# A change to a kernel

A Trainium2 kernel in raw Bass. Each change is traced through the code before it is run; then its result is given, and at the end why.

## The inputs

From the reference program:

~~~python
D_MODEL = 1024
BATCH = 1
SEQ = 512
DEPTH = 1
POOL_WIDTH = D_MODEL // 2
POOL_WINDOWS = (2, 4, 8, 16)
N_POOL_GROUPS = len(POOL_WINDOWS)
POOL_GROUP = POOL_WIDTH // N_POOL_GROUPS
HEAD_DIM = 64
N_HEADS = (D_MODEL // 2) // HEAD_DIM
N_KV = 2
HEADS_PER_KV = N_HEADS // N_KV
Q_WIDTH = N_HEADS * HEAD_DIM
KV_WIDTH = N_KV * HEAD_DIM
CMP_STRIDE = 16
CMP_BLOCK = 2 * CMP_STRIDE
CMP_HIDDEN = 4 * HEAD_DIM
SLC_BLOCK = 64
N_SELECT = 16
WINDOW = 512
Q_BLOCK = SLC_BLOCK
ALIBI_MAX = 8.0
MIX_SIZES = (POOL_WIDTH, Q_WIDTH, KV_WIDTH, KV_WIDTH, KV_WIDTH, KV_WIDTH, KV_WIDTH, KV_WIDTH, 3 * N_HEADS, 2 * D_MODEL)
MIX_IN = sum(MIX_SIZES)
V_SLOTS = (3, 5, 7)
D_FF = 2816
ALPHA = (2.0 * DEPTH) ** 0.25
BETA = (8.0 * DEPTH) ** -0.25
LN_EPS = 1e-5
NEG = -1e30
FORCE = 1e9
kernel_name = 'hybrid_pool_nsa_macaron_block'
~~~

The reference program's inputs, by name, type and shape:

~~~text
x: float32 [1, 512, 1024]
c: float32 [1, 1024]
ln_in_g: float32 [1024]
ln_in_b: float32 [1024]
w_ada: float32 [1, 1024, 9216]
b_ada: float32 [1, 9216]
ffn1_w_in: float32 [1, 1024, 5632]
ffn1_w_out: float32 [1, 2816, 1024]
ln1_g: float32 [1, 1024]
ln1_b: float32 [1, 1024]
w_mix_in: float32 [1, 1024, 3864]
pool_w: float32 [1, 4, 128, 128]
pool_scale: float32 [1, 512]
cmp_pos_k: float32 [1, 32, 64]
cmp_k_w1: float32 [1, 2048, 256]
cmp_k_w2: float32 [1, 256, 64]
cmp_pos_v: float32 [1, 32, 64]
cmp_v_w1: float32 [1, 2048, 256]
cmp_v_w2: float32 [1, 256, 64]
w_branch_a: float32 [1, 512, 1024]
w_branch_b: float32 [1, 512, 1024]
w_mix_out: float32 [1, 1024, 1024]
ln2_g: float32 [1, 1024]
ln2_b: float32 [1, 1024]
ffn2_w_in: float32 [1, 1024, 5632]
ffn2_w_out: float32 [1, 2816, 1024]
ln3_g: float32 [1, 1024]
ln3_b: float32 [1, 1024]
~~~

## The kernel

This version passes the check below. Parts that the changes do not touch are left out, as marked.

~~~python
import math
from contextlib import ExitStack
import numpy as np
import concourse.bass as bass
from concourse import mybir
F32 = mybir.dt.float32
F32R = mybir.dt.float32r
ALU = mybir.AluOpType
ACT = mybir.ActivationFunctionType
AX = mybir.AxisListType
P = 128
D = 1024
T = 512
KT = D // P
TT = T // P
F = 2816
FT = F // P
HEADS, HEAD = 8, 64
GROUPS = 2
HPG = HEADS // GROUPS
STRIDE = 16
N_CMP = T // STRIDE - 1
# ... lines 23 to 27 left out
NEG = -1e30
EPS = 1e-5
ALPHA = 2.0 ** 0.25
# ... lines 31 to 44 left out
C_BADA, C_LNG, C_LNB, C_PSCALE, C_C = 0, 72, 104, 136, 140
N_COLS = 148
LNS = 4
P_OFF = [0, 128, 384, 768]
P_LEN = 1280
# ... lines 50 to 56 stand in the diff
O_HHI = O_X + 4 * KT * T
O_HLO = O_HHI + 4 * KT * T
O_RAW = O_HLO + 4 * KT * T
# ... lines 60 to 62 left out
O_ACC = O_ADARAW + 3 * 2048
O_SCR = O_ACC + 3 * 4096
O_REGION = O_SCR + 4 * 2048
O_CONST = O_REGION + 2 * FT * 4 * T
# ... lines 67 to 73 stand in the diff
            return nc.alloc_sbuf_tensor_at(name, shape, dt, offset=offset)
        ctx.enter_context(nc.sbuf_tensor("whole", [P, 53200], F32))
        X = at("X", [P, KT, T], O_X)
        h_hi = at("h_hi", [P, KT, T], O_HHI, F32R)
        h_lo = at("h_lo", [P, KT, T], O_HLO, F32R)
# ... lines 79 to 81 left out
        ada_raw = at("ada_raw", [P, 3, 512], O_ADARAW)
        acc = at("acc", [P, 3, 1024], O_ACC)
        scr = at("scr", [P, 4, T], O_SCR)
# ... lines 85 to 91 stand in the diff
        V = at("V", [P, 2, TT, P], R + 12288)
        vT = at("vT", [P, 2, T], R + 16384)
        w1v = at("w1v", [P, PAIRS, 256], R)
# ... lines 95 to 119 left out
        ident = at("ident", [P, P], o)
        ones = at("ones", [P, P], o + 512)
        VC = at("VC", [P, P], o + 1024)
        colv = at("colv", [P, N_COLS], o + 1536)
        ada = at("ada", [P, 72], o + 2144)
        mod = at("mod", [P, 6, 8], o + 2432)
        cact = at("cact", [P, 8], o + 2624)
# ... lines 127 to 131 left out
        colp = at("colp", [P, 24], o + 4480)
        assert o + 4576 <= 229344
        psum = ctx.enter_context(nc.psum_tensor("psum", [P, 8, T], F32))
        def bank(n, w=T):
            return psum[:, n, 0:w]
        def sem(name):
            return ctx.enter_context(nc.semaphore(name))
        raw_landed = [sem(f"raw_landed{i}") for i in range(2)]
        ada_landed = [sem(f"ada_landed{i}") for i in range(3)]
        ada0_landed = [sem(f"ada0_landed{i}") for i in range(KT)]
# ... lines 142 to 147 left out
        split_done = sem("split_done")
        panels_used = sem("panels_used")
# ... lines 150 to 152 left out
        ada_acc_start = sem("ada_acc_start")
        ada_cols = sem("ada_cols")
        ada_taken = sem("ada_taken")
# ... lines 156 to 158 left out
        q_added = sem("q_added")
        sq_done = sem("sq_done")
        stats_ready = sem("stats_ready")
# ... lines 162 to 168 stand in the diff
        std_done = sem("std_done")
        mod_ready = sem("mod_ready")
        scaled = sem("scaled")
        xhat_done = sem("xhat_done")
        h_made = sem("h_made")
        h_hi_done = sem("h_hi_done")
        h_split = sem("h_split")
        x_scaled = sem("x_scaled")
        z_done = sem("z_done")
        tanh_done = sem("tanh_done")
        gated = sem("gated")
        hidden_made = sem("hidden_made")
        act_hi_done = sem("act_hi_done")
        act_split = sem("act_split")
        kv_blocks = sem("kv_blocks")
        act_evac = sem("act_evac")
# ... lines 185 to 225 left out
        N_ADA = {1: 6, "mix": 6, 2: 2}
# ... lines 227 to 236 left out
        def _(sp):
            def panel(p, src, width=1024, slot=None):
                need(sp, split_done, p - 1)
                sp.dma_start(raw[:, slot, 0:width], src).then_inc(raw_landed[slot], 16)
            def ada_unit(phase, step, q):
                u = ADA_BASE[phase] + N_ADA[phase] * step + q
                need(sp, ada_used, u - (2 if N_ADA[phase] == 6 else 1))
                col = (ADA_CHUNK[phase] + q // 2) * 1024 + (q % 2) * 512
                sp.dma_start(ada_raw[:, q % 3, :], ada_w[step, :, col:col + 512]).then_inc(
# ... lines 246 to 264 stand in the diff
                    step(it, False)
                ob = base + IN_PANELS
                with sp.Fori(0, 2) as it:
                    for m4 in range(4):
                        off = 0
                        for j, kn in enumerate(OUT_SPLIT):
                            i = 3 * m4 + j
                            panel(ob + 12 * it + i,
                                  ffn_out[n - 1, 4 * it + m4, :, off * P:(off + kn) * P],
                                  width=kn * P, slot=i % 2)
                            off += kn
# ... lines 276 to 285 stand in the diff
                p = B_MIX + i
                if name == "poolw":
                    panel(p, pool_w[:, :], width=512, slot=p % 2)
                else:
                    panel(p, mix_w[k8, :, :], slot=p % 2)
# ... lines 291 to 298 left out
            for i in range(3 * KT):
                branch_panel(i + 2)
                for q in range(2 * (i % 3), 2 * (i % 3) + 2):
                    ada_unit("mix", i // 3, q)
            for m in range(KT):
# ... lines 304 to 311 stand in the diff
        def _(gp):
            gp.memset(ones[:, :], 1.0).then_inc(memset_done, 1)
            def split(p, slot):
                gp.wait_ge(split_hi, p + 1)
                gp.tensor_tensor(w_lo[:, slot, :], raw[:, slot % 2, :], w_hi[:, slot, :].bitcast(F32),
                                 ALU.subtract).then_inc(split_done, 1)
            def splits(start, end):
# ... lines 319 to 321 left out
                with gp.Fori(head, tail) as it:
                    for slot in range(4):
                        split(4 * it + slot, slot)
                for p in range(4 * tail, end):
# ... lines 326 to 342 stand in the diff
                ws = slice(kk * P, (kk + 1) * P)
                pe.matmul(o_, w_hi[:, wslot, ws], xh, start=first, stop=False)
                pe.matmul(o_, w_hi[:, wslot, ws], xl, start=False, stop=False)
                return pe.matmul(o_, w_lo[:, wslot, ws], xh, start=False, stop=last)
            def panel_over_h(p, wslot, b, h_wait=None):
                pe.wait_ge(split_done, p + 1)
                for k in range(KT):
                    if h_wait is not None:
# ... lines 351 to 364 stand in the diff
                    for t in range(TT):
                        ins = pe.transpose(psum[:, 6 + i, t * P:(t + 1) * P],
                                           scr[:, i, t * P:(t + 1) * P], ident[:, :])
                    ins.then_inc(stats_ready, 1)
                for i in range(2):
                    pe.wait_ge(rows_made, 2 * L + i + 1)
# ... lines 371 to 403 stand in the diff
                                k += 1
                            ins.then_inc(panels_used, 1)
                out_tiles(0)
                out_tiles(1)
                pe.wait_ge(ada_taken, ada0 + N_ADA[n] // 2)
                norm_stats(1 if n == 1 else 3)
# ... lines 410 to 426 stand in the diff
                n = MIX8.index(name)
                b = n % 2
                if n in (2, 3):
                    pe.wait_ge(kv_blocks, 4 * (n - 1))
                if n > 3:
                    pe.wait_ge(act_evac, n - 3)
                p = pidx[name]
                panel_over_h(p, p % 4, b, h_wait)
# ... lines 435 to 464 left out
            pe.wait_ge(act_evac, MIX8.index("gate") - 1)
# ... lines 466 to 471 left out
            pe.wait_ge(act_evac, MIX8.index("q3") - 1)
# ... lines 473 to 561 left out
            for m in range(KT):
# ... lines 563 to 574 left out
                pe.wait_ge(split_done, p + 1)
# ... lines 576 to 579 left out
                for k in range(4):
                    ins = product(bank(b + 3), p % 4, 4 + k, o_hi[:, k, :], o_lo[:, k, :], k == 0, k == 3)
                ins.then_inc(panels_used, 1)
            pe.wait_ge(br_mixed, KT)
            pe.wait_ge(ada_used, ADA_BASE["mix"] + 8 * N_ADA["mix"])
# ... lines 585 to 591 stand in the diff
                for k in range(KT):
                    if m == 0:
                        pe.wait_ge(br_split, k + 1)
# ... lines 595 to 601 stand in the diff
        def _(act):
            chain = [0]
            def link(ins):
                chain[0] += 1
                ins.then_inc(act_chain, 1)
                act.wait_ge(act_chain, chain[0])
            def split(p, slot, filled):
                act.wait_ge(raw_landed[slot % 2], 16 * filled)
                need(act, panels_used, p - 3)
                act.activation(w_hi[:, slot, :], raw[:, slot % 2, :], ACT.Copy).then_inc(split_hi, 1)
            todo = [0]
            def split_before(used):
                while todo[0] < min(used + 3, N_PANELS):
                    p = todo[0]
                    split(p, p % 4, p // 2 + 1)
                    todo[0] += 1
            def wait_used(used):
                split_before(used)
                act.wait_ge(panels_used, used)
            def square(L, m):
# ... lines 622 to 624 left out
                else:
                    act.wait_ge(z_done, 8 * (L - 1) + m + 1)
                if m >= 2:
                    act.wait_ge(q_added, 7 * L + max(m - 2, 1))
                act.activation(scr[:, 2 + m % 2, :], X[:, m, :], ACT.Square).then_inc(sq_done, 1)
# ... lines 630 to 671 stand in the diff
                act.wait_ge(hidden_made, cb + FT)
                act.activation(act_hi[:, FT - 1, :], scr[:, (FT - 1) % 2, :], ACT.Copy).then_inc(act_hi_done, 1)
            act.dma_start(colv[:, :], cols[:, :]).then_inc(cols_landed, 16)
            act.dma_start(ident[:, :], ident_in[:, :]).then_inc(const_landed, 16)
# ... lines 676 to 679 left out
            act.activation(cact[:, :], colv[:, C_C:C_C + 8], ACT.Tanh, scale=0.5).then_inc(c_tanh, 1)
# ... lines 681 to 689 left out
            act.wait_ge(panels_used, B_MIX)
# ... lines 691 to 696 left out
            def taken(name):
                return B_MIX + MIX.index(name) + 1
            def k8_bank(name):
                return MIX8.index(name) % 2
            for g in range(4):
                wait_used(taken(f"u{g}"))
# ... lines 703 to 706 left out
                act.activation(pads[:, g % 2, 16:528], bank(k8_bank(f"u{g}")), ACT.Copy).then_inc(act_evac, 1)
                if g >= 1:
                    act.wait_ge(pool_delta, g + 1)
                    act.activation(pool_hi[:, g - 1, :], pads[:, 2 + (g - 1) % 2, 16:528],
# ... lines 711 to 724 stand in the diff
                wait_used(taken(f"q{j}"))
                act.activation(qT[:, j, :], bank(k8_bank(f"q{j}")), ACT.Copy, scale=HEAD ** -0.5).then_inc(act_evac, 1)
            act.wait_ge(cmp_shifted, 1)
            act.activation(Pc[:, :, :, 0:N_CMP], Pc[:, :, :, 0:N_CMP], ACT.Exp).then_inc(cmp_exp, 1)
            for br, name in enumerate(("kslc", "kwin")):
                wait_used(taken(name))
                act.activation(kT[:, br, :], bank(k8_bank(name)), ACT.Copy).then_inc(act_evac, 1)
            for g in range(4):
                act.wait_ge(pool_mixed, g + 1) if g < 3 else wait_used(taken("poolw"))
                act.activation(pool_hi[:, g, :], bank(4 + g % 2), ACT.Copy,
                               scale=colv[:, C_PSCALE + g:C_PSCALE + g + 1]).then_inc(poolout_hi, 1)
            for v, name in enumerate(("vslc", "vwin")):
                wait_used(taken(name))
                act.activation(vT[:, v, :], bank(k8_bank(name)), ACT.Copy).then_inc(act_evac, 1)
# ... lines 739 to 745 left out
            def take_turned(u):
                if u >= 2:
                    act.wait_ge(o_made, u - 1)
                for gi in (0, 2):
# ... lines 750 to 752 left out
                    act.activation(PT[:, u % 2, off:off + w], bank(PT_BANK[gi], w), ACT.Copy).then_inc(turned_act, 1)
            def take_head(h):
                j, g = h % HPG, h // HPG
                act.wait_ge(o_made, 2 * h + 2)
                act.activation(o_hi[64 * g:64 * g + 64, j, :], psum[64 * g:64 * g + 64, 6 + h % 2, :],
                               ACT.Copy).then_inc(o_hi_done, 1)
# ... lines 759 to 766 left out
            for m in range(KT):
                b = 4 * (m % 2)
                for q in range(2):
# ... lines 770 to 772 left out
                    act.activation(tab[:, m % 2, q, :], bank(b + q), ACT.Tanh, scale=0.5).then_inc(br_tanh, 1)
                act.wait_ge(br_mixed, m + 1)
                act.activation(mixed_hi[:, m, :], tab[:, m % 2, 0, :], ACT.Copy).then_inc(br_hi, 1)
# ... lines 776 to 787 left out
        def _(dve):
            chain = [0]
            def link(ins):
                chain[0] += 1
                ins.then_inc(dve_chain, 1)
                dve.wait_ge(dve_chain, chain[0])
# ... lines 794 to 806 left out
            def squares(L, m):
# ... lines 808 to 813 left out
                dve.tensor_tensor(scr[:, 1, :], a, scr[:, 2 + m % 2, :], ALU.add).then_inc(q_added, 1)
            def modulation(b, chunk):
# ... lines 816 to 819 left out
                dve.tensor_tensor(ada[:, 8 * chunk:8 * chunk + 8], colp[:, 0:8],
                                  colv[:, C_BADA + 8 * chunk:C_BADA + 8 * chunk + 8],
                                  ALU.add).then_inc(ada_taken, 1)
            def norm_columns(L):
                g = colv[:, C_LNG + 8 * L:C_LNG + 8 * L + 8]
                b = colv[:, C_LNB + 8 * L:C_LNB + 8 * L + 8]
                if L < 3:
                    sh = ada[:, 24 * L:24 * L + 8]
                    sc = ada[:, 24 * L + 8:24 * L + 16]
                    link(dve.tensor_scalar(mod[:, 5, :], sc, 1.0, None, ALU.add))
                    dve.tensor_tensor(mod[:, 0, :], mod[:, 5, :], g, ALU.mult)
                    link(dve.tensor_tensor(mod[:, 1, :], mod[:, 5, :], b, ALU.mult))
                    dve.tensor_scalar(mod[:, 2, :], g, ALPHA, None, ALU.mult)
                    dve.tensor_scalar(mod[:, 3, :], b, ALPHA, None, ALU.mult)
                    dve.tensor_tensor(mod[:, 1, :], mod[:, 1, :], sh, ALU.add).then_inc(mod_ready, 1)
                else:
                    dve.tensor_scalar(mod[:, 2, :], g, 1.0, None, ALU.mult)
                    dve.tensor_scalar(mod[:, 3, :], b, 1.0, None, ALU.mult).then_inc(mod_ready, 1)
            def norm(L):
# ... lines 839 to 848 left out
                dve.tensor_scalar(st[:, 3, :], st[:, 3, :], 0.0, EPS, ALU.max, ALU.add).then_inc(var_done, 1)
# ... lines 850 to 856 left out
                for i, row in enumerate((5, 7)):
                    if i:
                        dve.wait_ge(stats_small, L + 1)
                    dve.tensor_tensor(scr[:, i, :].rearrange("p (t c) -> p t c", c=P),
                                      ident[:, :].rearrange("p (o c) -> p o c", o=1).broadcast_to([P, TT, P]),
# ... lines 862 to 876 stand in the diff
                dve.wait_ge(ada_landed[q % 3], 16 * ada_slot_count(phase, step, q))
                a = acc[:, q // 2, (q % 2) * 512:(q % 2) * 512 + 512]
                if isinstance(step, int):
                    sc = cact[:, step:step + 1]
                else:
                    sc = cact[:, bass.ds(step, 1)]
                if isinstance(step, int) and step == 0:
                    dve.tensor_scalar(a, ada_raw[:, q % 3, :], sc, None, ALU.mult).then_inc(ada_used, 1)
                else:
                    dve.wait_ge(ada_used, u - N_ADA[phase] + 1)
                    dve.scalar_tensor_tensor(a, ada_raw[:, q % 3, :], sc, a, ALU.mult, ALU.add).then_inc(ada_used, 1)
            def feed_forward(n):
                base, cb = in_base(n), chunk_base(n)
                def lo(c, b):
                    dve.wait_ge(act_hi_done, cb + c + 1)
                    if isinstance(c, int):
                        hi, lo_ = act_hi[:, c, :], act_lo[:, c, :]
                    else:
# ... lines 895 to 917 stand in the diff
                    chunk(it, 0, False)
                    chunk(it, 1, False)
# ... lines 920 to 926 stand in the diff
                        modulation(6, gate_chunk + m)
                    if m == 0:
                        dve.wait_ge(ada_taken, cols0 + 1)
                        link(dve.tensor_scalar(mod[:, 4, :], ada[:, 8 * gate_chunk:8 * gate_chunk + 8], factor,
                                               None, ALU.mult))
                    if m == 3:
                        dve.wait_ge(ada_taken, cols0 + chunks)
                        dve.wait_ge(x_scaled, 8 * L)
                        norm_columns(L)
                    dve.wait_ge(panels_used, used(m))
                    dve.wait_ge(x_scaled, 8 * (L - 1) + m + 1)
                    dve.scalar_tensor_tensor(X[:, m, :], bank(4 + m % 2), mod[:, 4, m:m + 1], X[:, m, :],
                                             ALU.mult, ALU.add).then_inc(z_done, 1)
                    if m >= 1:
                        squares(L, m - 1)
                    sums(L, m)
                squares(L, KT - 1)
# ... lines 944 to 975 stand in the diff
            norm(1)
            norm_tiles(1)
            def taken(name):
                return B_MIX + MIX.index(name) + 1
            dve.wait_ge(h_split, 16)
# ... lines 981 to 984 left out
            for kv, name in enumerate(("kc", "vc")):
                dve.wait_ge(panels_used, taken(name))
# ... lines 987 to 996 left out
            for g, w in enumerate(WINDOWS):
                dve.wait_ge(act_evac, g + 1)
# ... lines 999 to 1003 left out
                step = 2
# ... lines 1005 to 1014 left out
                dve.tensor_tensor(s[:, 16:32], head, u[:, 16:32], ALU.subtract).then_inc(pool_delta, 1)
                if g >= 1:
                    dve.wait_ge(pool_hi_done, g)
                    dve.tensor_tensor(pool_lo[:, g - 1, :], pads[:, 2 + (g - 1) % 2, 16:528],
                                      pool_hi[:, g - 1, :].bitcast(F32), ALU.subtract).then_inc(pool_split, 1)
            dve.wait_ge(pool_hi_done, 4)
            dve.tensor_tensor(pool_lo[:, 3, :], pads[:, 3, 16:528],
                              pool_hi[:, 3, :].bitcast(F32), ALU.subtract).then_inc(pool_split, 1)
# ... lines 1023 to 1029 left out
            dve.scalar_tensor_tensor(scr[0:CROWS, 0, :], sq, 1.0, hb, ALU.add, ALU.mult).then_inc(cmp_act, 1)
# ... lines 1031 to 1134 left out
            for m in range(KT):
# ... lines 1136 to 1139 left out
                for q in range(2):
                    dve.wait_ge(br_tanh, 2 * m + q + 1)
                    dve.scalar_tensor_tensor(tab[:, m % 2, q, :], tab[:, m % 2, q, :], 1.0, bank(b + 2 + q),
                                             ALU.add, ALU.mult).then_inc(br_gated, 1)
                dve.wait_ge(br_gated, 2 * m + 2)
                dve.tensor_tensor(tab[:, m % 2, 0, :], tab[:, m % 2, 0, :], tab[:, m % 2, 1, :],
                                  ALU.add).then_inc(br_mixed, 1)
# ... lines 1147 to 1155 left out
def _tiles(w):
    K, N = w.shape
    return np.ascontiguousarray(w.reshape(K // P, P, N // P, P).transpose(2, 1, 0, 3)).reshape(N // P, P, K)
def _constants():
# ... lines 1160 to 1163 left out
    end = np.arange(N_CMP) * STRIDE + 2 * STRIDE - 1
    d = t[:, None] - end[None, :]
    slopes = 2.0 ** -np.arange(1.0, HEADS + 1)
    cb = np.where(d[:, None, :] < 0, NEG, -slopes[None, :, None] * d[:, None, :]).astype(np.float32)
    cb = cb.reshape(TT, P, HEADS, N_CMP).transpose(1, 0, 2, 3)
# ... lines 1169 to 1174 left out
def _mixer_columns():
    q0, kv0, g0 = 512, 1024, 1792
    br0 = g0 + 24
    at = {f"u{g}": np.arange(P) + P * g for g in range(4)}
# ... lines 1179 to 1181 left out
        at[n] = np.arange(P) + kv0 + P * i
# ... lines 1183 to 1187 left out
def kernel(**inputs):
# ... lines 1189 to 1193 left out
    arrays = {}
    arrays["xT"] = np.ascontiguousarray(a["x"][0].T.reshape(KT, P, T).transpose(1, 0, 2))
    arrays["cols"] = np.ascontiguousarray(np.concatenate(
        [column(a["b_ada"][0])] + [column(v) for v in (a["ln_in_g"], a["ln1_g"][0], a["ln2_g"][0], a["ln3_g"][0],
# ... lines 1198 to 1205 stand in the diff
    padded = np.concatenate([a["w_mix_in"][0], np.zeros((D, 1), np.float32)], axis=1)
    arrays["mix_w"] = _tiles(padded[:, cols])
    arrays["pool_w"] = np.ascontiguousarray(a["pool_w"][0].transpose(1, 0, 2)).reshape(P, 4 * P)
    heads = np.concatenate([np.concatenate([np.arange(64) + 64 * j, np.arange(64) + 64 * (4 + j)]) for j in range(4)])
    arrays["branch_w"] = np.concatenate([_tiles(a["w_branch_a"][0]), _tiles(a["w_branch_b"][0][heads])], axis=2)
    arrays["mixout_w"] = _tiles(a["w_mix_out"][0])
    arrays["w1"] = np.stack([a[n][0].reshape(PAIRS, P, 256).transpose(1, 0, 2) for n in ("cmp_k_w1", "cmp_v_w1")])
    arrays["w2"] = np.ascontiguousarray(
        np.stack([a[n][0].reshape(HID_T, P, HEAD) for n in ("cmp_k_w2", "cmp_v_w2")]).transpose(2, 0, 1, 3))
    arrays["pos"] = np.ascontiguousarray(
        np.stack([a[n][0].reshape(PAIRS, P).T for n in ("cmp_pos_k", "cmp_pos_v")], axis=1))
    arrays.update(_constants())
    nc = _bacc.Bacc("TRN2", target_bir_lowering=False, num_devices=1)
    ins = {}
    for name in arrays:
# ... lines 1221 to 1227 stand in the diff
    return np.ascontiguousarray(got.reshape(D, T).T).reshape(1, T, D)
~~~

## The check

Each version is built for the chip and then run in the instruction-level simulator with its race detector on. The run must end, and the outputs must be finite and agree with the reference within bounds. A version can fail by a data race, a semaphore race, a deadlock, NaN or inf, wrong values, a read of memory that it has not written, or a refusal by the build. The simulator fills memory that was never written with NaN and refuses most reads of bytes that still belong to an earlier tile.

## Change 1, to the kernel above

~~~diff
--- before.py
+++ after.py
@@ -50,7 +50,10 @@
 PT_OFF = [0, 512, 896, 1152]
 PT_GROUPS = [[0], [1], [2, 3]]
 PT_BANK = [4, 5, 0]
-ADA_DIRECT = 3
+FIRST = 6
+FIRST_PANELS = [[0, 1], [], [2], [], [3], [4], [5], [6]]
+POOL_NORM = 5
+LAST_ORDER = [0, 1, 5, 2, 3, 6, 4, 7]
 UNITS = [(h, br) for h in range(HEADS) for br in range(2)]
 SBUF_BASE = 16512
 O_X = SBUF_BASE
@@ -67,7 +70,7 @@
 def need(eng, sem, value):
     if not isinstance(value, int) or value > 0:
         eng.wait_ge(sem, value)
-def build(nc, xT, cols, ada_w, ffn_in, ffn_out, mix_w, pool_w, branch_w, mixout_w,
+def build(nc, xT, cols, ada_w, ada1, ffn_in, ffn_out, mix_w, pool_w, branch_w, mixout_w,
           w1, w2, pos, ident_in, dist_in, cbias_in, cmask_in, icnt_in, out):
     with ExitStack() as ctx:
         def at(name, shape, offset, dt=F32):
@@ -85,7 +88,8 @@
         hbuf = at("hbuf", [P, KT, T], O_REGION + 20480)
         act_hi = at("act_hi", [P, FT, T], O_REGION, F32R)
         act_lo = at("act_lo", [P, FT, T], O_REGION + FT * 2048, F32R)
-        ada_start = at("ada_start", [P, KT, 2048], O_REGION)
+        ada_first = [at(f"ada_first{k}", [P, KT, 2 * P], O_REGION + (8192 * k if k < 2 else 20480 + 8192 * k))
+                     for k in range(KT)]
         R = O_REGION
         qT = at("qT", [P, 4, T], R)
         kT = at("kT", [P, 2, T], R + 8192)
@@ -162,7 +166,14 @@
         stats_small = sem("stats_small")
         rows_made = sem("rows_made")
         rows_ready = sem("rows_ready")
-        ada_direct = sem("ada_direct")
+        rows_copied = sem("rows_copied")
+        first_step = sem("first_step")
+        first_acc = sem("first_acc")
+        first_cols = sem("first_cols")
+        first_summed = sem("first_summed")
+        first_mod = sem("first_mod")
+        xhat_pool = sem("xhat_pool")
+        pool_scaled = sem("pool_scaled")
         cmp_turned = sem("cmp_turned")
         cmp_hidden_T = sem("cmp_hidden_T")
         var_done = sem("var_done")
@@ -246,19 +257,20 @@
                     ada_landed[q % 3], 16)
             def feed_forward(n):
                 base = in_base(n)
-                def step(it, with_ada, with_panels=True):
+                def step(it, with_ada, started=0):
                     for j in range(4):
                         c = 2 * it + 2 + j // 2
-                        if with_panels:
+                        if j >= started:
                             panel(base + 4 * it + 4 + j, ffn_in[n - 1, c, j % 2, :, :], slot=j % 2)
                         if with_ada:
                             per = N_ADA[n]
                             for q in ([0, 1], [2], [3, 4], [5])[j]:
                                 if q < per:
                                     ada_unit(n, it, q)
-                for j in range(2 if n == 1 else 0, 4):
-                    panel(base + j, ffn_in[n - 1, j // 2, j % 2, :, :], slot=j % 2)
-                step(0, True)
+                if n == 2:
+                    for j in range(4):
+                        panel(base + j, ffn_in[n - 1, j // 2, j % 2, :, :], slot=j % 2)
+                step(0, True, 3 if n == 1 else 0)
                 with sp.Fori(1, KT) as it:
                     step(it, True)
                 with sp.Fori(KT, FT // 2 - 1) as it:
@@ -276,10 +288,10 @@
             for i in range(4):
                 sp.dma_start(X[:, 2 * i:2 * i + 2, :], xT[:, 2 * i:2 * i + 2, :]).then_inc(
                     x_landed[i], 16)
-            for j in range(2):
-                panel(j, ffn_in[0, 0, j, :, :], slot=j)
             for k in range(KT):
-                sp.dma_start(ada_start[:, k, :], ada_w[k, :, 0:2048]).then_inc(ada0_landed[k], 16)
+                for p in FIRST_PANELS[k]:
+                    panel(p, ffn_in[0, p // 2, p % 2, :, :], slot=p % 2)
+                sp.dma_start(ada_first[k][:, :, :], ada1[k, :, :, :]).then_inc(ada0_landed[k], 16)
             feed_forward(1)
             k8 = 0
             for i, name in enumerate(MIX):
@@ -304,8 +316,8 @@
                 p = B_MIXOUT + m
                 panel(p, mixout_w[m, :, :], slot=p % 2)
             feed_forward(2)
-            for m in range(KT):
-                sp.wait_ge(x_scaled, 8 * 3 + m + 1)
+            for i, m in enumerate(LAST_ORDER):
+                sp.wait_ge(x_scaled, 8 * 3 + i + 1)
                 sp.dma_start(out[m, :, :], X[:, m, :]).then_inc(out_stored, 16)
             sp.wait_ge(out_stored, 16 * KT)
         @block.gpsimd
@@ -326,17 +338,24 @@
                     split(p, p % 4)
             start = 0
             for L, end in enumerate((B_FFN1, B_MIX, B_FFN2)):
-                if end:
+                if L:
                     splits(start, end + 3)
-                else:
-                    for p in range(3):
-                        split(p, p)
-                start = end + 3
+                start = end + 3 if L else FIRST + 1
                 for m in range(KT):
+                    if L == 0:
+                        for p in FIRST_PANELS[m]:
+                            split(p, p % 4)
                     gp.wait_ge(h_hi_done, 8 * L + m + 1)
                     gp.tensor_tensor(h_lo[:, m, :], hbuf[:, m, :], h_hi[:, m, :].bitcast(F32),
                                      ALU.subtract).then_inc(h_split, 1)
             splits(start, N_PANELS)
+            gp.wait_ge(z_done, 8 * 3)
+            for m in range(POOL_NORM, KT):
+                gp.wait_ge(rows_copied, 2 * 1 + 1)
+                gp.tensor_tensor(X[:, m, :], X[:, m, :], scr[:, 2, :], ALU.mult).then_inc(pool_scaled, 1)
+                gp.wait_ge(rows_copied, 2 * 1 + 2)
+                gp.wait_ge(pool_scaled, m - POOL_NORM + 1)
+                gp.tensor_tensor(X[:, m, :], X[:, m, :], scr[:, 3, :], ALU.subtract).then_inc(xhat_pool, 1)
         @block.tensor
         def _(pe):
             def product(o_, wslot, kk, xh, xl, first, last):
@@ -351,14 +370,22 @@
                         pe.wait_ge(h_split, h_wait + k + 1)
                     ins = product(bank(b), wslot, k, h_hi[:, k, :], h_lo[:, k, :], k == 0, k == KT - 1)
                 ins.then_inc(panels_used, 1)
-            def turn_modulation(s, b, count, taken=None):
-                if taken is not None:
-                    pe.wait_ge(ada_taken, taken)
+            def turn_modulation(s, b, taken):
+                need(pe, ada_taken, taken)
                 for m in range(8):
                     ins = pe.transpose(psum[:, b + m // 4, (m % 4) * P:(m % 4) * P + P],
                                        acc[:, s, m * P:(m + 1) * P], ident[:, :])
-                if count:
-                    ins.then_inc(ada_cols, 1)
+                ins.then_inc(ada_cols, 1)
+            def turn_first(k):
+                pe.wait_ge(first_acc, 2 * (k + 1))
+                if k == 0:
+                    pe.wait_ge(rows_copied, 2)
+                if k >= 2:
+                    pe.wait_ge(first_summed, k - 1)
+                for q in range(4):
+                    ins = pe.transpose(psum[:, 6 + k % 2, q * P:(q + 1) * P],
+                                       acc[:, k % 2, q * P:(q + 1) * P], ident[:, :])
+                ins.then_inc(first_cols, 1)
             def norm_stats(L):
                 for i, added in enumerate((s_added, q_added)):
                     pe.wait_ge(added, 7 * (L + 1))
@@ -371,33 +398,46 @@
                     pe.matmul(bank(6 + i), ones[:, :], scr[:, i, :], start=True, stop=True).then_inc(rows_ready, 1)
             def feed_forward(n):
                 base, cb = in_base(n), chunk_base(n)
-                def chunk(it, c2, first=False):
+                def chunk(it, c2, b):
                     c = 2 * it + c2
-                    need(pe, hidden_made, cb + c - 1)
+                    need(pe, hidden_made, cb + c - 1 if b == 2 * c2 else 0)
                     for gu in range(2):
-                        panel_over_h(base + 2 * c + gu, 2 * c2 + gu, 2 * c2 + gu,
-                                     (0 if n == 1 else 16) if first and gu == 0 else None)
-                chunk(0, 0, True)
-                chunk(0, 1)
-                with pe.Fori(1, FT // 2) as it:
-                    chunk(it, 0)
-                    chunk(it, 1)
+                        panel_over_h(base + 2 * c + gu, 2 * c2 + gu, b + gu)
+                h0 = 0 if n == 1 else 16
+                if n == 1:
+                    turn_first(0)
+                for i in range(FIRST * KT):
+                    k, m = divmod(i, FIRST)
+                    if m == 0:
+                        if n == 1 and k + 1 < KT:
+                            turn_first(k + 1)
+                        pe.wait_ge(h_split, h0 + k + 1)
+                    if i % 8 == 0:
+                        pe.wait_ge(split_done, base + i // 8 + 1)
+                    ins = product(bank(m), (i // 8) % 4, i % 8, h_hi[:, k, :], h_lo[:, k, :], k == 0, k == KT - 1)
+                    if i % 8 == 7:
+                        ins.then_inc(panels_used, 1)
+                chunk(1, 1, 6)
+                with pe.Fori(2, FT // 2) as it:
+                    chunk(it, 0, 0)
+                    chunk(it, 1, 2)
                 ob = base + IN_PANELS
                 pe.wait_ge(ada_used, ADA_BASE[n] + 8 * N_ADA[n])
-                pe.wait_ge(act_split, cb + FT)
                 zb = 0 if n == 1 else 16
-                ada0 = 1 if n == 1 else 7
+                ada0 = 0 if n == 1 else 6
                 def out_tiles(it):
                     for m4 in range(4):
                         m = 4 * it + m4
                         if it == 0 and m4 < N_ADA[n] // 2:
-                            turn_modulation(m4, 6, True, ada0 + m4)
+                            turn_modulation(m4, 6, ada0 + m4)
                         if not isinstance(it, int) or m >= 2:
                             pe.wait_ge(z_done, zb + m - 1)
                         k = 0
                         for j, kn in enumerate(OUT_SPLIT):
                             i = 3 * m4 + j
                             pe.wait_ge(split_done, ob + 12 * it + i + 1)
+                            if it == 0 and m4 == 0:
+                                pe.wait_ge(act_split, cb + k + kn)
                             for kk in range(kn):
                                 ins = product(bank(4 + m4 % 2), i % 4, kk, act_hi[:, k, :],
                                               act_lo[:, k, :], k == 0, k == FT - 1)
@@ -410,17 +450,6 @@
             pe.wait_ge(memset_done, 1)
             pe.wait_ge(const_landed, 16 * 4)
             norm_stats(0)
-            for k in range(ADA_DIRECT):
-                pe.wait_ge(ada0_landed[k], 16)
-            pe.wait_ge(ada_acc_start, 1)
-            for c in range(16):
-                for k in range(ADA_DIRECT):
-                    ins = pe.matmul(psum[:, 5, c:c + 1], ada_start[:, k, c * P:(c + 1) * P], cact[:, k:k + 1],
-                                    start=(k == 0), stop=(k == ADA_DIRECT - 1))
-            ins.then_inc(ada_direct, 1)
-            pe.wait_ge(ada_acc_start, KT - ADA_DIRECT + 1)
-            turn_modulation(0, 0, False)
-            turn_modulation(1, 2, True)
             feed_forward(1)
             pidx = {name: B_MIX + i for i, name in enumerate(MIX)}
             def k8_panel(name, h_wait=None):
@@ -585,7 +614,7 @@
             for m in range(KT):
                 p = B_MIXOUT + m
                 if m < 3:
-                    turn_modulation(m, 6, True, 4 + m)
+                    turn_modulation(m, 6, 3 + m)
                 if m >= 2:
                     pe.wait_ge(z_done, 8 + m - 1)
                 pe.wait_ge(split_done, p + 1)
@@ -595,7 +624,7 @@
                     ins = product(bank(4 + m % 2), p % 4, k, mixed_hi[:, k, :], mixed_lo[:, k, :],
                                   k == 0, k == KT - 1)
                 ins.then_inc(panels_used, 1)
-            pe.wait_ge(ada_taken, 7)
+            pe.wait_ge(ada_taken, 6)
             norm_stats(2)
             feed_forward(2)
         @block.scalar
@@ -630,42 +659,66 @@
             def norm(L):
                 act.wait_ge(var_done, L + 1)
                 act.activation(st[:, 4, :], st[:, 3, :], ACT.Sqrt).then_inc(std_done, 1)
-                if L == 0:
-                    split_before(0)
-                act.wait_ge(mod_ready, L + 1)
+                if L in (0, 3):
+                    for i in range(2):
+                        act.wait_ge(rows_ready, 2 * L + i + 1)
+                        act.activation(scr[:, 2 + i, :], bank(6 + i), ACT.Copy).then_inc(rows_copied, 1)
+                if L:
+                    act.wait_ge(mod_ready, L + 1)
                 if L < 3:
                     def make_h(m):
                         act.wait_ge(xhat_done, 8 * L + m + 1)
+                        if L == 0:
+                            act.wait_ge(first_mod, m + 1)
                         act.activation(hbuf[:, m, :], X[:, m, :], ACT.Identity,
                                        bias=mod[:, 1, m:m + 1], scale=mod[:, 0, m:m + 1]).then_inc(h_made, 1)
-                    make_h(0)
+                    if L:
+                        make_h(0)
                     for m in range(KT):
-                        if m + 1 < KT:
+                        if L == 0:
+                            for p in FIRST_PANELS[m]:
+                                split(p, p % 4, p // 2 + 1)
+                                todo[0] += 1
+                            make_h(m)
+                        elif m + 1 < KT:
                             make_h(m + 1)
                         act.wait_ge(h_made, 8 * L + m + 1)
                         act.activation(h_hi[:, m, :], hbuf[:, m, :], ACT.Copy).then_inc(h_hi_done, 1)
-                for m in range(KT):
-                    act.wait_ge(xhat_done, 8 * L + m + 1)
+                if L == 0:
+                    act.wait_ge(mod_ready, 1)
+                for m in range(KT) if L < 3 else LAST_ORDER:
+                    if L == 3 and m >= POOL_NORM:
+                        act.wait_ge(xhat_pool, m - POOL_NORM + 1)
+                    else:
+                        act.wait_ge(xhat_done, 8 * L + m + 1)
                     act.activation(X[:, m, :], X[:, m, :], ACT.Identity,
                                    bias=mod[:, 3, m:m + 1], scale=mod[:, 2, m:m + 1]).then_inc(x_scaled, 1)
             def feed_forward(n):
                 base, cb = in_base(n), chunk_base(n)
-                def chunk(it, c2):
+                def chunk(it, c2, b=None):
                     c = 2 * it + c2
                     if not (isinstance(c, int) and c == 0):
                         act.wait_ge(hidden_made, cb + c)
                         act.activation(act_hi[:, c - 1, :] if isinstance(c, int) else
                                        act_hi[:, bass.ds(c - 1, 1), :].rearrange("p o t -> p (o t)"),
                                        scr[:, 1 - c2, :], ACT.Copy).then_inc(act_hi_done, 1)
-                    split(base + 2 * c + 3, (2 * c2 + 3) % 4, base // 2 + c + 2)
-                    act.wait_ge(panels_used, base + 2 * c + 1)
+                    if b is None:
+                        split(base + 2 * c + 3, (2 * c2 + 3) % 4, base // 2 + c + 2)
+                        act.wait_ge(panels_used, base + 2 * c + 1)
                     need(act, act_split, cb + c - 1)
-                    act.activation(scr[:, c2, :], bank(2 * c2), ACT.Tanh, scale=0.5).then_inc(tanh_done, 1)
-                    split(base + 2 * c + 4, 2 * c2, base // 2 + c + 3)
-                assert todo[0] == base + 3
-                chunk(0, 0)
-                chunk(0, 1)
-                with act.Fori(1, FT // 2) as it:
+                    act.activation(scr[:, c2, :], bank(2 * c2 if b is None else b), ACT.Tanh,
+                                   scale=0.5).then_inc(tanh_done, 1)
+                    if b is None:
+                        split(base + 2 * c + 4, 2 * c2, base // 2 + c + 3)
+                wait_used(base + FIRST)
+                for c in range(FIRST // 2):
+                    chunk(c // 2, c % 2, 2 * c)
+                p = base + 9
+                split(p, p % 4, p // 2 + 1)
+                act.wait_ge(panels_used, base + 7)
+                chunk(1, 1, 6)
+                split(p + 1, (p + 1) % 4, (p + 1) // 2 + 1)
+                with act.Fori(2, FT // 2) as it:
                     chunk(it, 0)
                     chunk(it, 1)
                 todo[0] = base + IN_PANELS + 3
@@ -711,14 +764,14 @@
                                    ACT.Copy).then_inc(pool_hi_done, 1)
             act.wait_ge(pool_delta, 5)
             act.activation(pool_hi[:, 3, :], pads[:, 3, 16:528], ACT.Copy).then_inc(pool_hi_done, 1)
-            wait_used(taken("gate"))
-            act.activation(vT[:, 0, :], bank(k8_bank("gate")), ACT.Tanh, scale=0.5).then_inc(act_evac, 1)
             act.wait_ge(cmp_hidden, 1)
             hb = psum[0:CROWS, 2, :]
             sq = scr[0:CROWS, 1, :]
             act.activation(sq, hb, ACT.Square).then_inc(cmp_sq, 1)
             act.wait_ge(cmp_arg, 1)
             act.activation(sq, sq, ACT.Tanh, scale=GELU_A).then_inc(cmp_tanh, 1)
+            wait_used(taken("gate"))
+            act.activation(vT[:, 0, :], bank(k8_bank("gate")), ACT.Tanh, scale=0.5).then_inc(act_evac, 1)
             wait_used(taken("q0"))
             act.activation(qT[:, 0, :], bank(k8_bank("q0")), ACT.Copy, scale=HEAD ** -0.5).then_inc(act_evac, 1)
             for j in range(1, 4):
@@ -862,15 +915,23 @@
                                       st[:, row, :].rearrange("p (t o) -> p t o", o=1).broadcast_to([P, TT, P]),
                                       ALU.mult).then_inc(rows_made, 1)
             def normalize_tile(L, m):
-                if m < KT:
-                    dve.wait_ge(rows_ready, 2 * L + 1)
-                    dve.tensor_tensor(X[:, m, :], X[:, m, :], bank(6), ALU.mult).then_inc(scaled, 1)
+                if m < (POOL_NORM if L == 3 else KT):
+                    if L in (1, 2):
+                        dve.wait_ge(rows_ready, 2 * L + 1)
+                    else:
+                        dve.wait_ge(rows_copied, 2 * (L // 3) + 1)
+                    dve.tensor_tensor(X[:, m, :], X[:, m, :], bank(6) if L in (1, 2) else scr[:, 2, :],
+                                      ALU.mult).then_inc(scaled, 1)
                 if m >= 1:
-                    dve.wait_ge(rows_ready, 2 * L + 2)
+                    if L in (1, 2):
+                        dve.wait_ge(rows_ready, 2 * L + 2)
+                    else:
+                        dve.wait_ge(rows_copied, 2 * (L // 3) + 2)
                     dve.wait_ge(scaled, 8 * L + m)
-                    dve.tensor_tensor(X[:, m - 1, :], X[:, m - 1, :], bank(7), ALU.subtract).then_inc(xhat_done, 1)
+                    dve.tensor_tensor(X[:, m - 1, :], X[:, m - 1, :], bank(7) if L in (1, 2) else scr[:, 3, :],
+                                      ALU.subtract).then_inc(xhat_done, 1)
             def norm_tiles(L):
-                for m in range(KT + 1):
+                for m in range((POOL_NORM if L == 3 else KT) + 1):
                     normalize_tile(L, m)
             def ada_unit(phase, step, q):
                 u = ADA_BASE[phase] + N_ADA[phase] * step + q
@@ -895,23 +956,26 @@
                         hi = act_hi[:, bass.ds(c, 1), :].rearrange("p o t -> p (o t)")
                         lo_ = act_lo[:, bass.ds(c, 1), :].rearrange("p o t -> p (o t)")
                     dve.tensor_tensor(lo_, scr[:, b, :], hi.bitcast(F32), ALU.subtract).then_inc(act_split, 1)
-                def chunk(it, c2, with_ada):
+                def chunk(it, c2, with_ada, b=None):
                     c = 2 * it + c2
                     if not (isinstance(c, int) and c == 0):
                         lo(c - 1, 1 - c2)
                     dve.wait_ge(tanh_done, cb + c + 1)
-                    dve.scalar_tensor_tensor(scr[:, c2, :], scr[:, c2, :], 1.0, bank(2 * c2),
+                    b0 = 2 * c2 if b is None else b
+                    dve.scalar_tensor_tensor(scr[:, c2, :], scr[:, c2, :], 1.0, bank(b0),
                                              ALU.add, ALU.mult).then_inc(gated, 1)
                     if with_ada:
                         per = N_ADA[n] // 2
                         for q in range(per * c2, per * c2 + per):
                             ada_unit(n, it, q)
                     dve.wait_ge(gated, cb + c + 1)
-                    dve.wait_ge(panels_used, base + 2 * c + 2)
-                    dve.tensor_tensor(scr[:, c2, :], scr[:, c2, :], bank(2 * c2 + 1), ALU.mult).then_inc(hidden_made, 1)
-                chunk(0, 0, True)
-                chunk(0, 1, True)
-                with dve.Fori(1, KT) as it:
+                    dve.wait_ge(panels_used, base + (FIRST if b is not None and b < FIRST else 2 * c + 2))
+                    dve.tensor_tensor(scr[:, c2, :], scr[:, c2, :], bank(b0 + 1), ALU.mult).then_inc(hidden_made, 1)
+                for q in range(N_ADA[n]):
+                    ada_unit(n, 0, q)
+                for c in range(4):
+                    chunk(c // 2, c % 2, c >= 2, 2 * c)
+                with dve.Fori(2, KT) as it:
                     chunk(it, 0, True)
                     chunk(it, 1, True)
                 with dve.Fori(KT, FT // 2) as it:
@@ -920,7 +984,7 @@
                 lo(FT - 1, (FT - 1) % 2)
             def residual(L, gate_chunk, factor, used):
                 chunks = 1 if L == 3 else 3
-                cols0 = {1: 1, 2: 4, 3: 7}[L]
+                cols0 = {1: 0, 2: 3, 3: 6}[L]
                 for m in range(KT):
                     if m < chunks:
                         dve.wait_ge(ada_cols, cols0 + m + 1)
@@ -944,32 +1008,45 @@
             dve.wait_ge(c_tanh, 1)
             link(dve.scalar_tensor_tensor(cact[:, :], cact[:, :], 1.0, colv[:, C_C:C_C + 8], ALU.add, ALU.mult))
             dve.tensor_scalar(cact[:, :], cact[:, :], 0.5, None, ALU.mult).then_inc(ada_acc_start, 1)
-            a01 = acc[:, 0:2, :].rearrange("p s c -> p (s c)")
             for m in range(KT):
                 sums(0, m)
                 if m >= 1:
                     squares(0, m)
+            g0, b0 = colv[:, C_LNG:C_LNG + 8], colv[:, C_LNB:C_LNB + 8]
+            dve.tensor_scalar(mod[:, 2, :], g0, ALPHA, None, ALU.mult)
+            dve.tensor_scalar(mod[:, 3, :], b0, ALPHA, None, ALU.mult).then_inc(mod_ready, 1)
+            def first_sums(k):
+                dve.wait_ge(ada0_landed[k], 16)
+                if k >= 2:
+                    dve.wait_ge(first_cols, k - 1)
+                for r in range(KT):
+                    a = acc[:, k % 2, (r % 2) * 2 * P:(r % 2) * 2 * P + 2 * P]
+                    w = ada_first[k][:, r, :]
+                    if r < 2:
+                        ins = dve.tensor_scalar(a, w, cact[:, r:r + 1], None, ALU.mult)
+                    else:
+                        dve.wait_ge(first_step, (KT - 2) * k + r - 1)
+                        ins = dve.scalar_tensor_tensor(a, w, cact[:, r:r + 1], a, ALU.mult, ALU.add)
+                    ins.then_inc(first_step if r < KT - 2 else first_acc, 1)
+            def first_columns(k):
+                dve.wait_ge(first_cols, k + 1)
+                dve.tensor_reduce(colp[:, 0:2], bank(6 + k % 2).rearrange("p (a s c) -> p s a c", a=2, s=2),
+                                  AX.XY, ALU.add).then_inc(first_summed, 1)
+                dve.wait_ge(first_summed, k + 1)
+                link(dve.tensor_tensor(ada[:, k:16:8], colp[:, 0:2], colv[:, C_BADA + k:C_BADA + 16:8], ALU.add))
+                link(dve.tensor_scalar(mod[:, 5, k:k + 1], ada[:, 8 + k:9 + k], 1.0, None, ALU.add))
+                dve.tensor_tensor(mod[:, 0, k:k + 1], mod[:, 5, k:k + 1], g0[:, k:k + 1], ALU.mult)
+                dve.scalar_tensor_tensor(mod[:, 1, k:k + 1], b0[:, k:k + 1], mod[:, 5, k:k + 1], ada[:, k:k + 1],
+                                         ALU.mult, ALU.add).then_inc(first_mod, 1)
+            first_sums(0)
             norm(0)
+            first_sums(1)
+            normalize_tile(0, 0)
             for k in range(KT):
-                normalize_tile(0, k)
-                if k >= ADA_DIRECT:
-                    dve.wait_ge(ada0_landed[k], 16)
-                    dve.wait_ge(ada_acc_start, k - ADA_DIRECT + 1)
-                    if k == ADA_DIRECT:
-                        ins = dve.tensor_scalar(a01, ada_start[:, k, :], cact[:, k:k + 1], None, ALU.mult)
-                    else:
-                        ins = dve.scalar_tensor_tensor(a01, ada_start[:, k, :], cact[:, k:k + 1], a01,
-                                                       ALU.mult, ALU.add)
-                    ins.then_inc(ada_acc_start, 1)
-            normalize_tile(0, KT)
-            dve.wait_ge(ada_direct, 1)
-            link(dve.tensor_tensor(ada[:, 0:16], psum[:, 5, 0:16], colv[:, C_BADA:C_BADA + 16], ALU.add))
-            dve.wait_ge(ada_cols, 1)
-            link(dve.tensor_reduce(colp[:, 0:16], psum[:, 0:4, :].rearrange("p b (m c) -> p (b m) c", c=P),
-                                   AX.X, ALU.add))
-            dve.tensor_tensor(ada[:, 0:16], ada[:, 0:16], colp[:, 0:16], ALU.add).then_inc(ada_taken, 1)
-            dve.wait_ge(ada_taken, 1)
-            norm_columns(0)
+                normalize_tile(0, k + 1)
+                if k + 2 < KT:
+                    first_sums(k + 2)
+                first_columns(k)
             feed_forward(1)
             ob1 = B_FFN1 + IN_PANELS
             residual(1, 2, 0.25, lambda m: ob1 + 3 * m + 3)
@@ -1198,8 +1275,11 @@
                                                       a["ln_in_b"], a["ln1_b"][0], a["ln2_b"][0], a["ln3_b"][0])]
         + [column(a["pool_scale"][0]), column(a["c"][0])], axis=1))
     arrays["ada_w"] = np.ascontiguousarray(a["w_ada"][0]).reshape(KT, P, 9 * D)
+    arrays["ada1"] = a["w_ada"][0][:, :2 * D].reshape(KT, P, 2, KT, P).transpose(3, 1, 0, 2, 4).reshape(KT, P, KT, 2 * P)
     def ffn_in(w):
-        return np.stack([_tiles(w[:, :F]), _tiles(w[:, F:])], axis=1)
+        panels = np.stack([_tiles(w[:, :F]), _tiles(w[:, F:])], axis=1).reshape(2 * FT, P, KT, P)
+        first = panels[:FIRST].transpose(2, 0, 1, 3).reshape(FIRST, KT, P, P).transpose(0, 2, 1, 3)
+        return np.concatenate([first, panels[FIRST:]]).reshape(FT, 2, P, D)
     arrays["ffn_in"] = np.stack([ffn_in(a["ffn1_w_in"][0]), ffn_in(a["ffn2_w_in"][0])])
     arrays["ffn_out"] = np.stack([_tiles(a["ffn1_w_out"][0]), _tiles(a["ffn2_w_out"][0])])
     cols = _mixer_columns()
@@ -1221,7 +1301,7 @@
         arrays[name] = np.ascontiguousarray(arrays[name])
         ins[name] = nc.dram_tensor(f"in_{name}", arrays[name].shape, F32, kind="ExternalInput").ap()
     out = nc.dram_tensor("out_0", (KT, P, T), F32, kind="ExternalOutput").ap()
-    build(nc, *[ins[n] for n in ("xT", "cols", "ada_w", "ffn_in", "ffn_out", "mix_w", "pool_w", "branch_w",
+    build(nc, *[ins[n] for n in ("xT", "cols", "ada_w", "ada1", "ffn_in", "ffn_out", "mix_w", "pool_w", "branch_w",
                                  "mixout_w", "w1", "w2", "pos", "ident", "dist", "cbias", "cmask", "icnt")], out)
     r = _run(nc, [{f"in_{n}": v for n, v in arrays.items()}], core_ids=[0])
     got = r.results[0]["out_0"]
~~~

### Trace

1. The hunks, in the diff's order.
   - Constants: `ADA_DIRECT` goes; `FIRST=6`, `FIRST_PANELS`, `POOL_NORM=5` and `LAST_ORDER` arrive. `ada1` is a new input.
   - `ada_start` becomes eight 8192-byte `ada_first` tiles. Eight semaphores are added and `ada_direct` is removed.
   - SP: panels 0 to 6 interleave with the `ada_first` loads; `step(0, True, 3)` for n=1; stores follow `LAST_ORDER`.
   - Pool: splits are interleaved in norm 0, and X tiles 5 to 7 are normalized at the end.
   - PE: `turn_first` on banks 6/7; six k-major accumulations in banks 0 to 5; chunk 3 in banks 6/7; `act_split` waits spread out; `ada_taken` counts drop by one.
   - ACT: rows copied to scr 2/3, new split placement, four peeled chunks, gate evacuation moved after the GELU work.
   - DVE: `first_sums`, `first_columns`, peeled chunks.
   - Host: `ada1` built, first six `ffn_in` panels reordered.

2. Memory of `ada_first`. Offsets in the region: k=0 at 0, k=1 at 8192..16384, k=2 at 36864, k=7 at 77824..86016. `hbuf` is 20480..36864. The region is 2·22·2048 = 90112 bytes. Nothing overlaps. `act_hi`/`act_lo` reuse these bytes only after `hidden_made`, which DVE issues after all `first_sums`, whose results PE has consumed through `first_acc`.

3. Host layouts. For `ada1`, [r,p,s,k,c] transposed by (3,1,0,2,4) gives [k,p,r,s,c], so `ada_first[k][:, r, :]` holds shift then scale. For `ffn_in`, [m,p,k,c] becomes [k,m,p,c], flat tile i=6k+m, then panel i//8, slice i%8. PE uses `divmod(i, FIRST)` with `(i // 8) % 4, i % 8`. i=7 is k=1, m=1; i=47 is k=7, m=5. They agree.

4. `first_sums` counts. r=0..5 raise `first_step`, r=6,7 raise `first_acc`. The wait is 6k+r-1: r=2 needs 6k+1 (r=0 done), r=7 needs 6k+6 (r=5 done). Each half of the accumulator alternates with r%2, so the dependence is exact. PE waits for 2(k+1). Reuse of `acc[:, k%2]` waits `first_cols >= k-1`, meaning turn k-2 is done.
   The reduce views bank columns as (a s c) and sums a and c, leaving [P,2]; `ada[:, k:16:8]` has two columns. The later readers of ada and mod 5 follow `link` waits.

5. Does `first_sums` read `cact` unordered? The last write increments `ada_acc_start`, which DVE no longer waits on. The Trainium skill's Vector engine page warns that a same-engine read-after-write is unsafe with nothing between. Here seven adds of `sums` and seven of `squares` lie between, chaining through accumulators, as do the two mod writes. The bodies that wait for `s_added`/`q_added` are partly left out, but a running sum into scr needs them, and such a wait covers the earlier DVE write. The printed lines show no race.

6. Banks 6/7. Row matmuls write them; ACT copies both; `turn_first(0)` waits `rows_copied` 2. Turn k≥2 waits `first_summed >= k-1`. Chunk 3 has no `hidden_made` wait because b=6 differs from 2. Its earlier readers are columns 6 and 7; PE has waited `h_split` 8, which needs `h_made` 8, hence `first_mod` 8 and `first_summed` 8. For n=2, `h_split` 24 needs all subtractions from bank 7. Closed both ways.

7. Startup cycle, by hand.
   - Panels 0,1 and ada tiles 0,1 issue freely. Panel 2 waits `split_done` 1, from ACT m=0, which needs only the norm.
   - Panel 4 (k=5) needs split 3, ACT m=2, behind `first_columns(1)`, needing ada tile 3, already issued.
   - Panel 5 needs split 4, ACT m=4, behind columns 3, needing ada tile 5, issued.
   - Panel 6 needs split 5: panel 4 at ACT m=5, with `panels_used` 1 (i=7, k=1), behind columns 4, needing tile 6. Issued before it. Tile 7 follows.
   - ACT split 5 needs used 2 (i=15, k=2); split 6 needs used 3 (i=23, k=3). PE's panel 4 starts at i=32, k=5, split at m=5.
   
   No cycle appears.

8. Handoff to steady state. ACT has `todo`=7; `wait_used(6)` splits 7 and 8. SP supplies 7 at j=3 after ada units 3,4 need `ada_used` 1,2; DVE supplies those before any chunk. Split 9 waits filled 5, used 6; split 10 filled 6, used 7. Loop c=4 starts with split 11, slot 3, filled 6, then 12, slot 0, filled 7. The last is base+46, so `todo`=base+47. Pool resumes at 7. For n=2 `todo` starts at base+3 and splits 3 to 8 need used base+5 at most, which PE reaches as each split arrives.

9. Chunks. Chunks 0 to 2 read banks 2c and 2c+1 after used 6; chunk 3 waits 7 then 8. PE chunk 4 on banks 0,1 waits hidden 3, chunk 5 waits 4. DVE step-1 ada units run in chunks 2,3 and steps 2 to 7 in the loop; total 8·N. Out tile 0 waits `act_split` up to cb+22, the `OUT_SPLIT` sum. `ada_cols` and `ada_taken` start at 0, 3, 6 on both sides.

10. The final norm. `rows_copied` reaches 3 and 4 after `rows_ready` 7 and 8, so every statistic has read X. Pool touches SBUF only, multiplies tile m, waits its own `pool_scaled`, subtracts. DVE does tiles 0 to 4; at m=5 it only subtracts tile 4. ACT waits `xhat_pool` m-4. SP uses the same order, so `x_scaled` 24+i+1 matches the stored tile. `mod_ready` 1 comes from the early mod 2/3 writes, and `norm_columns(1)` waits `x_scaled` 8 before overwriting them.

11. Gate move. ACT now waits `cmp_hidden` before evacuating gate. Could PE need gate evacuated first? The printed `pe.wait_ge(act_evac, MIX8.index("gate") - 1)` needs it; where `cmp_hidden` is raised is left out. ACT has split three panels past u3 by then, so splits do not obviously starve PE. The printed lines show no cycle.

12. Weighed: every printed count, bank and layout closes. The riskiest new access is PE writing banks 6/7 for chunk 3 with no direct wait; `pe.wait_ge(h_split, h0 + k + 1)` closes it. What remains is the unseen position of `cmp_hidden`. The forecast is a pass.

Verdict before the run: it passes the check (chance of passing: 80 in 100).

### Result

The version passed the check.

## Why change 1 passed

A near version failed with a data race:

~~~text
PsumBankConflict: PSUM bank conflict (core 0): Activation READ(psum) and the earlier DVE READ(psum) both use PSUM bank 6, partitions 0-31, and nothing orders them: the earlier instruction is DVE instruction #951 and engine Activation is only synchronized with DVE instructions through #948.
Prior Instruction I-7773 : DVE TensorTensor wait:S[rows_ready]>=7 out=[dt.float32@X_49_set+512:[[4096, 128], [1, 512]]] in=[dt.float32@X_49_set+512:[[4096, 128], [1, 512]], dt.float32@psum_set+3072:[[4096, 128], [1, 512]]] op=AluOpType.mult  update:S[scaled]++1
[cut]
~~~

From that version to this one:

~~~diff
--- before.py
+++ after.py
@@ -917,17 +917,17 @@
             def normalize_tile(L, m):
                 if m < (POOL_NORM if L == 3 else KT):
-                    if L:
+                    if L in (1, 2):
                         dve.wait_ge(rows_ready, 2 * L + 1)
                     else:
-                        dve.wait_ge(rows_copied, 1)
-                    dve.tensor_tensor(X[:, m, :], X[:, m, :], bank(6) if L else scr[:, 2, :],
+                        dve.wait_ge(rows_copied, 2 * (L // 3) + 1)
+                    dve.tensor_tensor(X[:, m, :], X[:, m, :], bank(6) if L in (1, 2) else scr[:, 2, :],
                                       ALU.mult).then_inc(scaled, 1)
                 if m >= 1:
-                    if L:
+                    if L in (1, 2):
                         dve.wait_ge(rows_ready, 2 * L + 2)
                     else:
-                        dve.wait_ge(rows_copied, 2)
+                        dve.wait_ge(rows_copied, 2 * (L // 3) + 2)
                     dve.wait_ge(scaled, 8 * L + m)
-                    dve.tensor_tensor(X[:, m - 1, :], X[:, m - 1, :], bank(7) if L else scr[:, 3, :],
+                    dve.tensor_tensor(X[:, m - 1, :], X[:, m - 1, :], bank(7) if L in (1, 2) else scr[:, 3, :],
                                       ALU.subtract).then_inc(xhat_done, 1)
             def norm_tiles(L):
~~~

The easiest place to break is the last norm. For `L in (0, 3)` ACT runs `act.activation(scr[:, 2 + i, :], bank(6 + i), ACT.Copy)` once `rows_ready` reaches 2L+i+1, which at L=3 is 7 for bank 6 and 8 for bank 7.

The near version sent DVE to `bank(6) if L`, so at L=3 it also read bank 6 on `rows_ready` 7. Two engines then read one bank with nothing ordering them. The message shows this: the DVE multiply waits `S[rows_ready]>=7`, reads psum offset 3072 = 6·512, and writes X at +512, which is tile 1. The Activation instruction is cut off, but the message names its engine and bank, and the copy is the one printed ACT read of bank 6 in this norm.

In this version DVE takes `scr[:, 2, :]` behind `dve.wait_ge(rows_copied, 2 * (L // 3) + 1)`, which is 3 at L=3, and `scr[:, 3, :]` behind 4. ACT is then the only engine that reads the row results from either bank there. At L=1 and L=2 DVE reads the banks and ACT makes no copy.

The deciding rule is in the message. The Trainium skill's PSUM page agrees: ScalarE and VectorE reads of one bank and quadrant at the same time collide, even read against read.

The trace in hindsight. The forecast was right. Step 10 came nearest: it checked `rows_copied` 3 and 4, but for the order against the statistics' reads of X. It did not ask which engines read banks 6 and 7 in the last norm, so the near version's fault was never tested. Step 6 looked at those banks for the first norm, chunk 3 and the second feed-forward only, and step 12 called chunk 3 the riskiest access.

Step 5 rested on the omitted bodies of `sums` and `squares`, and step 11 on the omitted place where `cmp_hidden` is raised. The pass settles both doubts for the simulator: no race on `cact` and no deadlock from the moved gate evacuation. It settles neither for the chip.

To carry over. When a change makes ACT copy a PSUM bank to SBUF for certain norms, check for each of those norms that DVE reads the copy behind the copy's semaphore. Two reads of one bank and quadrant by two engines conflict too when nothing orders them.
